# A change to a kernel

A Trainium2 kernel in raw Bass. Each change is traced through the code before it is run; then its result is given, and at the end why.

## The inputs

From the reference program:

~~~python
D_MODEL = 1024
BATCH = 1
SEQ = 256
DEPTH = 2
DEC_BATCH = 1
DEC_SEQ = 32
PAST_LEN = 256
CHUNK = 64
MIX_W = 256
N_BRANCH = 4
NORM_EPS = 1e-6
A_HEADS = 4
A_HEAD = 64
A_DECAY_LORA = 32
A_AAA_LORA = 32
A_GATE_LORA = 64
A_GN_EPS = 64e-5
A_SIZES = (MIX_W, MIX_W, MIX_W, A_DECAY_LORA, A_AAA_LORA, A_GATE_LORA)
A_PROJ = sum(A_SIZES)
B_HEADS = 4
B_HEAD = 64
B_IDX_HEADS = 4
B_IDX_DIM = 32
B_TOPK = 256
B_QBLOCK = 128
B_SIZES = (B_HEADS * B_HEAD, B_HEAD, B_HEAD, B_IDX_HEADS * B_IDX_DIM, B_IDX_DIM, B_IDX_HEADS)
B_PROJ = sum(B_SIZES)
C_GROUPS = 4
C_GROUP_W = MIX_W // C_GROUPS
C_WINDOWS = (2, 4, 8, 16)
C_STATE = max(C_WINDOWS) - 1
D_HEADS = 4
D_KV_HEADS = 2
D_GROUP = D_HEADS // D_KV_HEADS
D_HEAD = 64
WINDOW = 128
D_SIZES = (D_HEADS * D_HEAD, D_KV_HEADS * D_HEAD, D_KV_HEADS * D_HEAD)
D_PROJ = sum(D_SIZES)
GATE_PROJ = N_BRANCH * D_MODEL
TOP_SIZES = (A_PROJ, B_PROJ, MIX_W, D_PROJ, GATE_PROJ)
P_IN = sum(TOP_SIZES)
REL_BUCKETS = 32
REL_MAX_DIST = 128
~~~

The reference program's inputs, by name, type and shape:

~~~text
x_prompt: float32 [1, 256, 1024]
x_sample: float32 [1, 32, 1024]
state_a_shift: float32 [2, 1, 1, 896]
state_a_wkv: float32 [2, 1, 4, 64, 64]
cache_b_k: float32 [2, 1, 256, 64]
cache_b_v: float32 [2, 1, 256, 64]
cache_b_idx: float32 [2, 1, 256, 32]
state_c_pool: float32 [2, 1, 15, 256]
cache_d_k: float32 [2, 1, 128, 2, 64]
cache_d_v: float32 [2, 1, 128, 2, 64]
norm_mix: float32 [2, 1024]
w_in: float32 [2, 1024, 6308]
a_mu: float32 [2, 896]
a_w0: float32 [2, 256]
a_w2: float32 [2, 32, 256]
a_a0: float32 [2, 256]
a_a2: float32 [2, 32, 256]
a_g2: float32 [2, 64, 256]
a_kk: float32 [2, 4, 64]
a_ka: float32 [2, 4, 64]
a_rk: float32 [2, 4, 64]
a_ln_w: float32 [2, 4, 64]
a_ln_b: float32 [2, 4, 64]
b_qn: float32 [2, 64]
b_kn: float32 [2, 64]
c_w: float32 [2, 4, 64, 64]
c_scale: float32 [2, 256]
d_qn: float32 [2, 64]
d_kn: float32 [2, 64]
d_sink: float32 [2, 4]
rel_bias: float32 [32, 8]
w_branch: float32 [2, 4, 256, 1024]
w_out: float32 [2, 1024, 1024]
norm_ffn: float32 [2, 1024]
f_gate: float32 [1, 1024, 2816]
f_up: float32 [1, 1024, 2816]
f_down: float32 [1, 2816, 1024]
router: float32 [1, 1024, 8]
e_gate: float32 [1, 8, 1024, 3584]
e_up: float32 [1, 8, 1024, 3584]
e_down: float32 [1, 8, 3584, 1024]
~~~

## The kernel

This version passes the check below. Parts that the changes do not touch are left out, as marked.

~~~python
from contextlib import ExitStack
import numpy as np
import concourse.bass as bass
from concourse import mybir
F32 = mybir.dt.float32
F32R = mybir.dt.float32r
I32 = mybir.dt.int32
U32 = mybir.dt.uint32
ALU = mybir.AluOpType
ACT = mybir.ActivationFunctionType
AXX = mybir.AxisListType.X
P = 128
D = 1024
KD = D // P
TP, TS = 256, 32
T = TP + TS
L = 2
HD = 64
WIN = 128
CST = 15
CHUNK = 64
BLK = [(0, 128), (128, 128), (256, 32)]
NE = 8
CAP = 128
FF0, FF1 = 2816, 3584
C0 = FF0 // P
C1 = FF1 // P
RING = 4
RAW = 4
# ... lines 30 to 35 stand in the diff
EPS = 1e-6
GN_EPS = 64e-5
INV_SQRT_E = float(np.exp(-0.5))
BANNED = -3.0e38
TAKEN = -3.4e38
TAKEN_LINE = -3.2e38
ZC = CST + TP + CST + TS
CP0, CS0 = CST, CST + TP + CST
JW = 512
RELW = 640
ARENA = 7168
HLO_AT = 1280
SETUP_AT = 6516
ROWS_AT = 3600
REL_COPIES = 16
PAIRS = C1 // 2
UNIT = 2048
SLOTS, HIS = 7, 4
PER_EXPERT = 3 * PAIRS
DOUBLE = 2 * PER_EXPERT
PV = {}
_at = 0
for _name, _n in (("norm_mix", 8), ("norm_ffn", 8), ("a_mu", 7), ("a_w0", 2), ("a_a0", 2), ("a_kk", 2), ("a_ka", 2),
                  ("a_rk", 2), ("a_ln_w", 2), ("a_ln_b", 2), ("c_scale", 2), ("b_qn", 1), ("b_kn", 1), ("d_qn", 1),
                  ("d_kn", 1)):
    PV[_name] = _at
    _at += _n
NPV = _at
CC = {}
_at = 0
for _name, _n in (("ident", 128), ("mean_d", 128), ("sum64", 128), ("twice", 128), ("four", 128),
                  ("upper", 256), ("lower", 128), ("half", 2), ("adm", 384), ("win", 384),
                  ("reset", 288), ("cnt", 32), ("rw", 2), ("before", 128), ("flip", 128), ("ones", 128), ("iota", CAP)):
    CC[_name] = _at
    _at += _n
NCC = _at
ORDER = (2, 0, 3, 1)
LAST = ORDER[3]
SHEETS = [("in", t) for t in range(18)] + [("gate", LAST, d) for d in range(KD)]
for _i in ORDER[0:3]:
    for _half in range(2):
        SHEETS += [("branch", _i, _half)] + [("gate", _i, d) for d in range(4 * _half, 4 * _half + 4)]
SHEETS += [("branch", LAST, 0), ("branch", LAST, 1)] + [("out", d) for d in range(KD)]
SHEET_AT = {k: n for n, k in enumerate(SHEETS)}
assert len(SHEETS) == 3 * MIX
STEPS = [("D", 0, 0, (0, 1, 2), None), ("D", 1, 0, (3, 4, 5), None), ("D", 2, 0, (6, 7), 0),
         ("B", 0, 3, (0, 1, 2), 1), ("B", 1, 3, (3, 4, 5), 2), ("B", 2, 3, (6, 7), None)]
class Seen:
    def __init__(self):
        self.n = {}
    def __call__(self, name, k=1):
        self.n[name] = self.n.get(name, 0) + k
        return self.n[name]
def build(nc, a, o):
    with ExitStack() as ctx:
        total = [0]
        def sb(name, cols, dt=F32):
            total[0] += cols * 4
            return ctx.enter_context(nc.sbuf_tensor(name, [P, cols], dt))
        sems = {}
        class Sems:
            def __getitem__(self, name):
                if name not in sems:
                    sems[name] = ctx.enter_context(nc.semaphore(name))
                return sems[name]
        s = Sems()
        ps = ctx.enter_context(nc.psum_tensor("ps", [P, 8, 512], F32))
        rel_rows_dram = nc.dram_tensor("rel_rows", [8, REL_COPIES * RELW], F32, kind="Internal")
# ... lines 104 to 179 left out
        sig2 = v3(lw_, 2, T)
# ... lines 181 to 265 left out
        def _(sp):
# ... lines 267 to 271 left out
            for l in range(L):
                for j in range(MIX):
# ... lines 274 to 282 left out
                    elif l:
# ... lines 284 to 415 left out
        def _(pe):
# ... lines 417 to 421 left out
            def take(l, key):
                if l == 0 and SHEET_AT[key] < 2:
                    pe.wait_ge(s[("first_sheet_in", "ring_full_0")[SHEET_AT[key]]], 16)
                elif SHEET_AT[key] % 3 == 0:
                    pe.wait_ge(*ring_full_at(44 * l + SHEET_AT[key] // 3))
            def free_upto(first, l, k):
                to_mix = MIX - RING if l == L - 1 else MIX
                done = min(k // 3, to_mix) if freed[0] < to_mix else k // 3
                if done > freed[0]:
                    first.then_inc(s["mix_free" if freed[0] < to_mix else "chunk_free"], done - freed[0])
                    freed[0] = done
# ... lines 433 to 476 left out
            def in_tiles(l, t0, t1):
                for t in range(t0, t1):
# ... lines 479 to 484 left out
                    elif t > RAW + 1:
                        pe.wait_ge(s["in_made"], 14 * l + t - RAW - 1)
                    split_tile(l, ("in", t), t % 2, "in_full")
            def gates_a(l, d0, d1):
                for d in range(d0, d1):
# ... lines 490 to 493 left out
                    split_tile(l, ("gate", LAST, d), d % 2, "ga_full")
# ... lines 495 to 541 left out
                i.then_inc(s["idx_full"], 1)
            def logits(kind, b):
                t0, nt = BLK[b]
                nk = (128, 256)[b] if b < 2 else 0
                for hh in range(4):
                    j, par = hh // 2, hh % 2
                    r = slice(64 * par, 64 * par + 64)
                    q = zq[r, j + (0 if kind == "B" else 3), t0:t0 + nt]
                    k = kdup[r] if kind == "B" else zq[r, 5]
                    kc = kbc[r, :] if kind == "B" else dkc[r, :]
                    if b < 2:
                        i = mm(ps[0:nt, 2 + hh, 0:nk], q, k[:, 0:nk], start=True, stop=True)
                    else:
                        w = 256 if kind == "B" else 128
                        mm(ps[0:nt, 2 + hh, 0:w], q, kc, start=True, stop=True)
                        i = mm(ps[0:nt, 2 + hh, w:w + 32], q, k[:, t0:t0 + nt], start=True, stop=True)
                i.then_inc(s["lg_full"], 1)
            def key_blocks(kind, b):
                if b == 2:
                    return [(0, 128), (128, 128), (256, 32)] if kind == "B" else [(0, 128), (128, 32)]
                return [(0, 128), (128, 128)][:b + 1]
            def turn_probs(kind, b):
                t0, nt = BLK[b]
                pe.wait_ge(s["prob_made"], n("prob_made"))
                for kb, (k0, nk) in enumerate(key_blocks(kind, b)):
                    for hh in range(4):
                        bank = 6 + kb if b < 2 else 6
                        c0 = 128 * hh if b < 2 else 128 * kb + 32 * hh
                        i = nc.tensor.transpose(ps[0:nk, bank, c0:c0 + nt], lg[0:nt, hh, k0:k0 + nk], ident[0:nt, 0:nt])
                i.then_inc(s["pt_full"], 1)
            def weighted(kind, b):
                t0, nt = BLK[b]
                kbs = key_blocks(kind, b)
                pt = PT if b < 2 else PTs
                pe.wait_ge(s["pt_made"], n("pt_made"))
                for hh in range(4):
                    j, par = hh // 2, hh % 2
                    for kb, (k0, nk) in enumerate(kbs):
                        new = b < 2 or kb == len(kbs) - 1
                        if kind == "B":
                            v = vB[0:nk, kb if b < 2 else 2] if new else vbc3[:, kb]
                        else:
                            v = (vD[0:nk, kb if b < 2 else 2] if new else dvc[:, :])[:, 64 * par:64 * par + 64]
                        i = mm(ps[64 * par:64 * par + 64, 2, nt * j:nt * j + nt], v, pt[0:nk, kb, hh, 0:nt],
                               start=(kb == 0), stop=(kb == len(kbs) - 1))
                i.then_inc(s["pv_full"], 1)
            def gate_part(l, br, d, k0, k1):
                done = KD * ORDER.index(br) + d
                key = ("gate", br, d)
                if k0 == 0:
                    if d % 4 == 0:
                        take(l, ("branch", br, d // 4))
                    take(l, key)
                    if done:
                        pe.wait_ge(s["sig_made"], 24 * l + done)
                w = sheet(l, key).rearrange("p (k c) -> p k c", k=KD)
                for k in range(k0, k1):
                    i = mm(ps[:, 0, 0:T], w[:, k, :], h[:, k], start=(k == 0), stop=(k == KD - 1))
                    if k == 0:
                        free_upto(i, l, SHEET_AT[key] - d % 4 - 1)
                if k1 == KD:
                    i.then_inc(s["g_full"], 1)
            def branch_part(l, br, d):
                done = KD * ORDER.index(br) + d
                if br == 0 and d == 0:
                    pe.wait_ge(s["y_0_made"], n("y_0_made"))
                if br == LAST:
# ... lines 609 to 618 stand in the diff
            def first_step(l):
                kind, b, br, tiles, _ = STEPS[0]
                gate_part(l, br, tiles[1], 0, 4)
                pe.wait_ge(s["prep_made"], n("prep_made", 2))
                logits(kind, b)
                gate_part(l, br, tiles[1], 4, 8)
                gate_part(l, br, tiles[2], 0, 8)
                turn_probs(kind, b)
                for d in tiles:
                    branch_part(l, br, d)
                weighted(kind, b)
            def attention(l):
                first_step(l)
                for kind, b, br, tiles, ahead in STEPS[1:]:
                    first, last = tiles[0], tiles[-1]
                    gate_part(l, br, first, 0, 2)
                    pe.wait_ge(s["pv_read"], n("pv_read"))
                    if ahead is not None:
                        index_scores(ahead)
                    gate_part(l, br, first, 2, 5)
                    if ahead is not None:
                        pe.wait_ge(s["idx_read"], n("idx_read"))
                    logits(kind, b)
                    gate_part(l, br, first, 5, 8)
                    branch_part(l, br, first)
                    if len(tiles) == 3:
                        gate_part(l, br, tiles[1], 0, 8)
                        branch_part(l, br, tiles[1])
                        turn_probs(kind, b)
                        gate_part(l, br, last, 0, 8)
                    else:
                        gate_part(l, br, last, 0, 4)
                        keep_busy(7, 8 if kind == "D" else 14)
                        turn_probs(kind, b)
                        gate_part(l, br, last, 4, 8)
                    branch_part(l, br, last)
                    weighted(kind, b)
                pe.wait_ge(s["pv_read"], n("pv_read"))
            def logit_part(l, k):
                if k == 0:
                    pe.wait_ge(s["router_made"], 1)
                pe.wait_ge(s["out_added"], KD * l + k + 1)
                i = mm(ps[0:NE, 7, 0:T], router[:, k, :], x[:, k], start=(k == 0), stop=(k == KD - 1))
                if k == KD - 1:
                    i.then_inc(s["rt_full"], 1)
            def out_tiles(l):
                n("merged", 32 * l + 24 - n("merged", 0))
                for d in range(KD):
                    if d >= 2:
                        pe.wait_ge(s["out_added"], KD * l + d - 1)
                    col_tile(l, ("out", d), 2 + d % 2 if d < 2 else d % 2, "out_full", m, each="merged" if d == 0 else None)
                    if l and d:
                        logit_part(l, d - 1)
                if l:
                    logit_part(l, KD - 1)
            def rwkv_block(l, b):
                tiles = (3 * b, 3 * b + 1, 3 * b + 2)[:3 if b < 2 else 2]
                def fill(q, k0, k1):
                    gate_part(l, 2, tiles[q], k0, k1)
                t0, nt = BLK[b]
                tk = slice(t0, t0 + nt)
                cs = min(CHUNK, nt)
                nch = nt // cs
                levels = 5 if cs == 64 else 4
                def raw(bank, lhs):
                    for hh in range(4):
                        j, r = hh // 2, slice(64 * (hh % 2), 64 * (hh % 2) + 64)
# ... lines 686 to 704 left out
                        for j in range(2):
                            i = nc.tensor.transpose(ps[0:nt, bank, 256 * q + 128 * j:256 * q + 128 * j + 128],
                                                    src[:, j, tk], ident)
                i.then_inc(s["wT_full"], 1)
                fill(0, 2, 4)
                pe.wait_ge(s["P_up"], n("P_up"))
                def square(lv):
                    if lv < levels:
                        for hh in range(4):
                            i = mm(ps[0:nt, 4, nt * hh:nt * hh + nt], LM[0:nt, hh, 0:nt], BM[0:nt, hh, 0, 0:nt],
                                   start=True, stop=True)
                    for hh in range(4):
                        i = mm(ps[0:nt, 5, nt * hh:nt * hh + nt], BM[0:nt, hh, 0, 0:nt], LM[0:nt, hh, 0:nt],
                               start=True, stop=True)
                    i.then_inc(s["XY_full"], 1)
                square(1)
                for lv in range(1, levels + 1):
                    if lv == 3:
                        branch_part(l, 2, tiles[0])
                    fill(0 if lv < 3 else 1, *((4, 6), (6, 8), (0, 2), (2, 4), (4, 6))[lv - 1])
                    if lv == 2:
                        pe.wait_ge(s["T_up"], n("T_up"))
                        for hh in range(4):
                            i = mm(ps[0:nt, 7, 64 * hh:64 * hh + 64], KM[0:nt, hh, 0, 0:nt], TV[0:nt, 64 * hh:64 * hh + 64],
                                   start=True, stop=True)
                        i.then_inc(s["akv_full"], 1)
                    pe.wait_ge(s["Y_up"], n("Y_up"))
                    if lv == 1:
                        pe.wait_ge(s["KM_made"], n("KM_made"))
                    if lv > 1:
                        pe.wait_ge(s["P_up"], n("P_up"))
                    for hh in range(4):
                        i = mm(ps[0:nt, 6, nt * hh:nt * hh + nt], LM[0:nt, hh, 0:nt], Pm[0:nt, hh, 0:nt],
                               start=True, stop=True)
                    i.then_inc(s["PX_full"], 1)
                    if lv < levels:
                        pe.wait_ge(s["X_up"], n("X_up"))
                        square(lv + 1)
                fill(1, *((6, 8) if levels == 5 else (4, 6)))
                pe.wait_ge(s["P_up"], n("P_up"))
                pe.wait_ge(s["akv_up"], n("akv_up"))
                for hh in range(4):
                    i = mm(ps[0:nt, 2, 128 * hh:128 * hh + 128], Pm[0:nt, hh, 0:nt],
                           AV[0:nt, hh].rearrange("p c k -> p (c k)"), start=True, stop=True)
                i.then_inc(s["GH_full"], 1)
                if b < 2:
                    branch_part(l, 2, tiles[1])
                    fill(2, 0, 2)
                else:
                    fill(1, 6, 8)
                pe.wait_ge(s["GH_up"], n("GH_up"))
                for j in range(2):
                    oc = slice(nt * j, nt * j + nt)
                    for par in range(2):
                        mm(ps[64 * par:64 * par + 64, 3, oc], GH[0:nt, 0, 2 * j + par, :], BM[0:nt, 2 * j + par, 1, 0:nt],
                           start=True, stop=False)
                    i = mm(ps[:, 3, oc], ident, AR[:, j, 1, tk], start=False, stop=True)
                i.then_inc(s["QT_full"], 1)
                if b < 2:
                    fill(2, 2, 4)
                else:
                    branch_part(l, 2, tiles[1])
                pe.wait_ge(s["GM_up"], n("GM_up"))
                for c in range(nch):
                    for j in range(2):
                        i = mm(ps[:, 4, 256 * c + 128 * j:256 * c + 128 * j + 128],
                               GM[0:nt, c, 0, 2 * j:2 * j + 2, :].rearrange("p h k -> p (h k)"),
                               TBK[0:nt, 0, 128 * j:128 * j + 128], start=True, stop=True)
# ... lines 773 to 778 stand in the diff
                    si = 2 * b + c if b < 2 else 5
                    if c:
                        pe.wait_ge(s["S_up"], n("S_up"))
                    for j in range(2):
                        jc = slice(128 * j, 128 * j + 128)
                        mm(ps[:, 5, jc], TBK[0:nt, 0, jc], GM[0:nt, c, 1, 2 * j:2 * j + 2, :].rearrange("p h k -> p (h k)"),
                           start=True, stop=False)
                        mm(ps[:, 5, jc], TBK[0:nt, 1, jc], Vm[0:nt, c, jc], start=False, stop=False)
                        i = mm(ps[:, 5, jc], AT[:, c, j, :], SS[:, si, j, :], start=False, stop=True)
                    i.then_inc(s["S_full"], 1)
                    if b < 2 and c == 0:
# ... lines 790 to 795 stand in the diff
                        hh = 2 * j + par
                        out = ps[64 * par:64 * par + 64, 6, oc]
                        mm(out, GH[0:nt, 1, hh, :], BM[0:nt, hh, 1, 0:nt], start=True, stop=False)
                        mm(out, TV[0:nt, 64 * hh:64 * hh + 64], KM[0:nt, hh, 1, 0:nt], start=False, stop=False)
                    for c in range(nch):
                        si = 2 * b + c if b < 2 else 5
                        i = mm(ps[:, 6, nt * j + cs * c:nt * j + cs * c + cs], SS[:, si, j, :], QT[:, j, cs * c:cs * c + cs],
                               start=False, stop=(c == nch - 1))
                i.then_inc(s["O_full"], 1)
            def keep_busy(bank, count):
                for _ in range(count):
                    mm(ps[:, bank, 0:128], SS[:, 0, 0, :], SS[:, 0, 1, :], start=True, stop=True)
            def dense():
# ... lines 809 to 815 stand in the diff
                            z = mm(ps[:, 6 + q, 0:T], slot[:, MIX % RING, q, 128 * k:128 * k + 128], xg[:, k],
                                   start=(k == 0), stop=(k == KD - 1))
                    z.then_inc(s["gu_full"], 1)
                def second_gu():
                    outs = [ps[:, 2 + q, 0:T] for q in range(2)]
                    tile = lambda w, q, k: w[:, room_of(("gate", "up")[q], 1), 128 * k:128 * k + 128]
                    pe.wait_ge(s["gu_hi_made"], 2)
                    for q in range(2):
                        for k in range(KD):
                            if q == 0:
                                pe.wait_ge(s["h_hi_made"], KD + k + 1)
                            mm(outs[q], tile(w_hi, q, k), h_hi[:, k], start=(k == 0), stop=False)
                    pe.wait_ge(s["gu_lo_made"], 2)
                    for q in range(2):
                        for k in range(KD):
                            mm(outs[q], tile(w_lo, q, k), h_hi[:, k], start=False, stop=False)
                    for k in range(KD):
                        pe.wait_ge(s["h_lo_made"], KD + k + 1)
                        for q in range(2):
                            z = mm(outs[q], tile(w_hi, q, k), h_lo[:, k], start=False, stop=(k == KD - 1))
                    z.then_inc(s["gu_full"], 1)
                def sheet_of(kind, c, i, bank):
                    q = kind == "up"
                    r = room_of(kind, i)
                    out = ps[:, bank, 0:T]
                    tile = lambda w, k: w[:, r, 128 * k:128 * k + 128]
                    pe.wait_ge(s["gu_hi_made"], 2 * c + (q - 1))
                    for k in range(KD):
                        mm(out, tile(w_hi, k), h_hi[:, k], start=(k == 0), stop=False)
                    for k in range(KD):
                        mm(out, tile(w_hi, k), h_lo[:, k], start=False, stop=False)
                    pe.wait_ge(s["gu_lo_made"], 2 * c + (q - 1))
                    for k in range(KD):
                        z = mm(out, tile(w_lo, k), h_hi[:, k], start=False, stop=(k == KD - 1))
                    return z
                def gu(c, i):
                    sheet_of("gate", c, i, 2 * (i % 2))
                    sheet_of("up", c, i, 2 * (i % 2) + 1).then_inc(s["gu_full"], 1)
                def last_downs():
                    for c in (C0 - 2, C0 - 1):
                        r, i = room_of("down", c) if c == C0 - 2 else LAST_ROOM, c
                        pe.wait_ge(s["d_lo_made"], c + 1)
                        pe.wait_ge(s["hT_made"], c + 1)
                        for d in range(KD):
                            if c == C0 - 1:
                                pe.wait_ge(s["ffn_added"], KD * (C0 - 2) + d + 1)
                            elif d < 4:
                                pe.wait_ge(s["ffn_added"], KD * c + d - 3)
                            elif d == 6:
                                pe.wait_ge(s["hidden_made"], C0)
                            out, cols = ps[:, LAST_BANK[d], 0:T], slice(128 * d, 128 * d + 128)
                            mm(out, w_hi[:, r, cols], hT_lo[:, i % 2], start=True, stop=False)
                            mm(out, w_lo[:, r, cols], hT_hi[:, i % 2], start=False, stop=False)
                            mm(out, w_hi[:, r, cols], hT_hi[:, i % 2], start=False, stop=True).then_inc(s["down_full"], 1)
                def down(c, i, static):
                    r = room_of("down", i)
                    pe.wait_ge(s["d_lo_made"], c + 1)
                    pe.wait_ge(s["hT_made"], c + 1)
                    for d in range(KD):
                        if not (static and 8 * c + d < 4):
                            pe.wait_ge(s["ffn_added"], 8 * c + d - 3)
                        out, cols = ps[:, 4 + d % 4, 0:T], slice(128 * d, 128 * d + 128)
                        mm(out, w_hi[:, r, cols], hT_lo[:, i % 2], start=True, stop=False)
                        mm(out, w_lo[:, r, cols], hT_hi[:, i % 2], start=False, stop=False)
                        mm(out, w_hi[:, r, cols], hT_hi[:, i % 2], start=False, stop=True).then_inc(s["down_full"], 1)
                raw_gu()
                second_gu()
                down(0, 0, True)
# ... lines 884 to 1031 left out
                pe.wait_ge(s["route_made"], 1)
                pe.wait_ge(s["pad_zero"], 4)
                for w in range(2):
                    pe.wait_ge(s["htm_lo_made"], 3 * w + 3)
                    gather(w, 3 + w)
                for w in range(2):
                    pe.wait_ge(s["hgtm_made"], w + 1)
                    turn_tokens(w, 5 + w)
                for w in range(2):
                    pe.wait_ge(s["hghi_made"], w + 1)
                    pe.wait_ge(s["hglo_made"], w + 1)
                    gate_up(0, w, w, 0, 0)
                expert(0, 0, True, False)
                expert(0, 1, False, False)
                pe.wait_ge(s["npass_made"], 1)
                final = pe.value_load(npass[0:1, 1:2], min_val=3, max_val=11)
                with pe.Fori(1, pe.snap(final - 1), 2) as it2:
                    expert(it2, 0, False, False)
                    expert(it2, 1, False, False)
                    then2 = pe.snap(it2 + 1)
                    expert(then2, 0, False, False)
                    expert(then2, 1, False, False)
                expert(final, 0, False, False)
                expert(final, 1, False, True)
                m0 = pe.snap(final * 16)
                for half in range(2):
                    pe.wait_ge(s["yhi_made"], final * 2 + 2 + half)
                    pe.wait_ge(s["ylo_made"], final * 2 + 2 + half)
                    for d in range(4 * half, 4 * half + 4):
                        if d >= 4:
                            pe.wait_ge(s["moe_added"], m0 + 16 + d - 3)
                        scatter(d, (7, 3, 0, 1)[d % 4])
            def rel_rows():
                pe.wait_ge(s["rel_in"], 32)
                bias = arena[0:32, SETUP_AT + RELW:SETUP_AT + RELW + 8]
                mm(ps[0:8, 2, 0:512], bias, arena[0:32, SETUP_AT:SETUP_AT + 512], start=True, stop=True)
                mm(ps[0:8, 3, 0:128], bias, arena[0:32, SETUP_AT + 512:SETUP_AT + RELW], start=True, stop=True) \
                    .then_inc(s["rel_full"], 1)
            def keep_running(count):
                for _ in range(count):
                    mm(ps[:, 7, 0:128], SS[:, 0, 0, :], SS[:, 0, 1, :], start=True, stop=True)
            pe.wait_ge(s["state_zero"], 1)
            keep_running(22)
            pe.wait_ge(s["const_in"], 16)
            for l in range(L):
                freed[0] = 0
                in_tiles(l, 0, RAW)
                if l == 0:
                    rel_rows()
                in_tiles(l, RAW, 11)
                if l == 0:
                    pe.wait_ge(s["const_rest_in"], 16)
                if l == 0:
                    pe.wait_ge(s["rel_row_made"], 1)
                lora_products()
                in_tiles(l, 11, 12)
                pe.wait_ge(s["lora_read"], n("lora_read"))
                head_sums(t1, 2, "squares_made", "head_full")
                in_tiles(l, 12, 15)
                head_sums(t1, 4, "rk_made", "head_full")
                in_tiles(l, 15, 18)
                gates_a(l, 0, 2)
                pe.wait_ge(s["rwkv_in"], n("rwkv_in"))
                qk_norm()
                gates_a(l, 2, 4)
                pe.wait_ge(s["qk_read"], n("qk_read"))
                pool_products()
                gates_a(l, 4, 8)
# ... lines 1100 to 1109 stand in the diff
                attention(l)
                for d in range(KD):
                    branch_part(l, LAST, d)
                out_tiles(l)
                mm(ps[:, 5, 0:1], ident, const[:, 0:1], start=True, stop=True) \
                    .then_inc(s["chunk_free" if l == L - 1 else "mix_free"], MIX - freed[0])
                if l == 0:
                    dense()
                else:
                    norm_mean(6)
                    keep_busy(0, 8)
                    experts()
        @block.scalar
        def _(act):
            n = Seen()
            fn = nc.scalar.activation
            def norm(name, value, step):
                for k in range(KD):
                    act.wait_ge(s[name], value + step * k)
                    fn(h[:, k], x[:, k], ACT.Square).then_inc(s["sq_made"], 1)
                act.wait_ge(s["root_in"], n("root_in"))
                fn(t288, t288, ACT.Sqrt).then_inc(s["root_made"], 1)
            def sheet_high(l, at):
                act.wait_ge(*ring_full_at(44 * l + at // 3))
                if at >= RAW + 4:
                    old = at - 4
                    if old < 18:
                        act.wait_ge(s["in_full"], 18 * l + old + 1)
                    else:
                        act.wait_ge(s["ga_full"], KD * l + old - 18 + 1)
                fn(wi_hi[:, at % 4], slot[:, (44 * l + at // 3) % RING, at % 3], ACT.Copy).then_inc(s["wihi_made"], 1)
            def h_high(l):
                for k in range(KD):
                    act.wait_ge(s["h_made"], 2 * KD * l + k + 1)
                    fn(hn_hi[:, k], h[:, k], ACT.Copy).then_inc(s["h_hi_made"], 1)
            def in_tiles(l):
                dest = [za[:, t] for t in range(7)] + [zq[:, 0], zq[:, 1], zq[:, 2], zi, zk, None, None, zq[:, 3],
                                                      zq[:, 4], zq[:, 5], zv]
                n("in_full", RAW)
                sheet_high(l, RAW)
                h_high(l)
                for k in range(1, 4):
                    sheet_high(l, RAW + k)
                for t in range(RAW, 18):
                    act.wait_ge(s["in_full"], n("in_full"))
                    if dest[t] is not None:
                        fn(dest[t], ps[:, t % 2, 0:T], ACT.Copy).then_inc(s["in_made"], 1)
                    else:
                        fn(zc[:, t - 12, CP0:CP0 + TP], ps[:, t % 2, 0:TP], ACT.Copy)
                        fn(zc[:, t - 12, CS0:ZC], ps[:, t % 2, TP:T], ACT.Copy).then_inc(s["in_made"], 1)
                    sheet_high(l, t + 4)
                    if t == 8:
                        lora_in()
                    if t == 10:
                        lora_out()
                    if t == 12:
                        kk_root()
                    if t == 13:
                        decays()
                act.wait_ge(s["in_made"], 14 * (l + 1))
                fn(rstd, zq, ACT.Square).then_inc(s["squares_made"], 1)
            def lora_in():
                act.wait_ge(s["zs_made"], n("zs_made", 2) - 1)
                fn(t1[0:32, 0], zs[0:32, 6], ACT.Tanh)
                fn(t1[64:128, 0], zs[64:128, 6], ACT.Sigmoid).then_inc(s["lora_made"], 1)
            def lora_out():
                act.wait_ge(s["lora_full"], n("lora_full"))
                act.wait_ge(s["layer_in"], n("layer_in", 16 * 11))
# ... lines 1178 to 1238 left out
            def sigmoid(l, br, d):
                done = KD * ORDER.index(br) + d
                act.wait_ge(s["g_full"], n("g_full"))
                if done >= 2:
                    act.wait_ge(s["merged"], 32 * l + done - 1)
                fn(sig2[:, done % 2], ps[:, 0, 0:T], ACT.Sigmoid).then_inc(s["sig_made"], 1)
            def attention(l):
                for kind, b, br, tiles, ahead in STEPS:
                    if ahead is not None:
                        index_relu(ahead)
                    if (kind, b) == STEPS[0][0:2]:
# ... lines 1250 to 1295 left out
            def head_norm(l):
                act.wait_ge(s["oc_made"], n("oc_made"))
                fn(t1, oT, ACT.Square).then_inc(s["squares_made"], 1)
                sigmoid(l, STEPS[0][2], STEPS[0][3][0])
# ... lines 1300 to 1465 left out
        def _(dve):
# ... lines 1467 to 1627 left out
                    then(v.tensor_scalar(w, w, TAKEN_LINE, -1e30, ALU.is_gt, ALU.mult))
            def relation(kind, b):
                t0, nt = BLK[b]
                nk = (128, 256, 288 if kind == "B" else 160)[b]
                j0 = (256, 128, 0 if kind == "B" else 128)[b]
                return T_rel[0:nt, (0 if kind == "B" else 4):(4 if kind == "B" else 8), j0:j0 + nk]
            def mask(kind, b):
                t0, nt = BLK[b]
                nk = (128, 256, 288)[b]
                if kind == "B":
                    mk = work[0:nt, 0:nk].unsqueeze(1).to_broadcast([nt, 4, nk])
                elif b < 2:
                    mk = c_("win", nk, nt, 128 * b).unsqueeze(1).to_broadcast([nt, 4, nk])
                else:
                    return
                then(v.tensor_tensor(bm[0:nt, :, 0:nk], relation(kind, b), mk, ALU.add))
            def scores(kind, b):
                t0, nt = BLK[b]
                nk = (128, 256, 288 if kind == "B" else 160)[b]
                rel = relation(kind, b) if (kind, b) == ("D", 2) else bm[0:nt, :, 0:nk]
                dve.wait_ge(s["lg_full"], n("lg_full"))
                z = lg[0:nt, :, 0:nk]
                then(v.scalar_tensor_tensor(z, ps[0:nt, 2:6, 0:nk], 0.125, rel, ALU.mult, ALU.add))
                then(v.tensor_reduce(mx[0:nt], z, AXX, ALU.max))
                if kind == "D":
                    then(v.tensor_tensor(mx[0:nt], mx[0:nt], sink[0:nt, :], ALU.max))
                    then(v.tensor_scalar(nm[0:nt], mx[0:nt], -1.0, None, ALU.mult))
                    v.tensor_tensor(es[0:nt], sink[0:nt, :], nm[0:nt], ALU.add).then_inc(s["lg_made"], 1)
                else:
                    v.tensor_scalar(nm[0:nt], mx[0:nt], -1.0, None, ALU.mult).then_inc(s["lg_made"], 1)
            def probs(kind, b):
                t0, nt = BLK[b]
                nk = (128, 256, 288 if kind == "B" else 160)[b]
                dve.wait_ge(s["exp_made"], n("exp_made"))
                if kind == "D":
                    then(v.tensor_tensor(sm[0:nt], sm[0:nt], es[0:nt], ALU.add))
                then(v.reciprocal(rs[0:nt], sm[0:nt]))
                z = lg[0:nt, :, 0:nk]
                v.tensor_tensor(z, z, rs[0:nt].unsqueeze(2).to_broadcast([nt, 4, nk]), ALU.mult).then_inc(s["prob_made"], 1)
            def attention(l):
                mask("D", 0)
                for i, (kind, b, br, tiles, ahead) in enumerate(STEPS):
                    scores(kind, b)
                    if i == 0:
                        dve.wait_ge(s["root_made"], n("root_made"))
                        then(v.reciprocal(kk, kk))
                        probs(kind, b)
                        then(v.tensor_tensor(oT, oT, kk, ALU.mult))
                        v.tensor_tensor(oT, oT, bonus, ALU.add).then_inc(s["y_0_made"], 1)
                    merge(l, br, tiles[0], tiles[0] + 1)
                    if ahead is not None:
                        index_sums(ahead)
                    if i:
                        probs(kind, b)
                    if ahead is not None:
                        choose(ahead, 0, 4)
                    if len(tiles) == 3:
                        merge(l, br, tiles[1], tiles[1] + 1)
                    if ahead is not None:
                        choose(ahead, 4, 9)
                    if i < 5:
                        mask(*STEPS[i + 1][0:2])
                    merge(l, br, tiles[-1], tiles[-1] + 1)
            def merge(l, br, d0, d1):
                for d in range(d0, d1):
                    k = KD * ORDER.index(br) + d
                    dve.wait_ge(s["br_full"], n("br_full"))
                    if br == LAST:
# ... lines 1696 to 1702 stand in the diff
                        then(v.tensor_tensor(g, g, ps[:, bank, 0:T], ALU.mult))
                        v.tensor_tensor(m[:, d], m[:, d], g, ALU.add).then_inc(s["merged"], 1)
            def rwkv_block(l, b):
                t0, nt = BLK[b]
                cs = min(CHUNK, nt)
                nch = nt // cs
                levels = 5 if nch == 2 else 4
                upper = const[0:nt, CC["upper"]:CC["upper"] + 256].rearrange("p (c t) -> p c t", c=2)[:, :, 0:nt]
                upper4 = upper.unsqueeze(1).to_broadcast([nt, 2, 2, nt])
                def masked(bank, dst):
                    dve.wait_ge(s["wBK_full"], n("wBK_full"))
                    for par in range(2):
                        i = v.tensor_tensor(dst[0:nt, par::2, :, 0:nt],
                                            ps[0:nt, bank + par, 0:4 * nt].rearrange("p (j c t) -> p j c t", j=2, c=2),
                                            upper4, ALU.mult)
                    return i
                masked(2, BM).then_inc(s["BM_made"], 1)
                dve.wait_ge(s["BM_made"], n("BM_made"))
                dve.wait_ge(s["wL_full"], n("wL_full"))
                for par in range(2):
                    v.tensor_tensor(LM[0:nt, par::2, 0:nt], ps[0:nt, 4 + par, 0:2 * nt].rearrange("p (j t) -> p j t", j=2),
                                    c_("lower", nt, nt).unsqueeze(1).to_broadcast([nt, 2, nt]), ALU.mult)
                v.tensor_tensor(Pm[0:nt, :, 0:nt], BM[0:nt, :, 0, 0:nt],
                                ident[0:nt, 0:nt].unsqueeze(1).to_broadcast([nt, 4, nt]), ALU.add).then_inc(s["P_up"], 1)
                n("P_up")
                masked(6, KM).then_inc(s["KM_made"], 1)
                for lv in range(1, levels + 1):
                    dve.wait_ge(s["XY_full"], n("XY_full"))
                    v.tensor_copy(LM[0:nt, :, 0:nt], ps[0:nt, 5, 0:4 * nt].rearrange("p (h t) -> p h t", h=4)) \
                        .then_inc(s["Y_up"], 1)
                    dve.wait_ge(s["PX_full"], n("PX_full"))
                    v.tensor_tensor(Pm[0:nt, :, 0:nt], Pm[0:nt, :, 0:nt],
                                    ps[0:nt, 6, 0:4 * nt].rearrange("p (h t) -> p h t", h=4), ALU.add) \
                        .then_inc(s["P_up"], 1)
                    n("P_up")
                    if lv == 3:
                        merge(l, 2, 3 * b, 3 * b + 1)
                dve.wait_ge(s["GH_up"], n("GH_up"))
                for c in range(nch):
                    if nch == 2:
                        i = v.tensor_scalar(GM[0:nt, c], GH[0:nt], c_("half", 1, nt, c), None, ALU.mult)
                    else:
                        i = v.tensor_copy(GM[0:nt, c], GH[0:nt])
                i.then_inc(s["GM_up"], 1)
                merge(l, 2, 3 * b + 1, 3 * b + 2)
                dve.wait_ge(s["AT_full"], n("AT_full"))
                v.tensor_tensor(AT[:, 0:nch].rearrange("p c j k -> p (c j) k"),
                                ps[:, 4, 0:256 * nch].rearrange("p (c k) -> p c k", c=2 * nch),
                                ident.unsqueeze(1).to_broadcast([P, 2 * nch, P]), ALU.add).then_inc(s["AT_up"], 1)
                for c in range(nch):
                    so = 2 * b + c + 1 if b < 2 else 6
                    te = t0 + cs * (c + 1) - 1
                    dve.wait_ge(s["S_full"], n("S_full"))
                    for j in range(2):
                        i = v.scalar_tensor_tensor(SS[:, so, j, :], ps[:, 5, 128 * j:128 * j + 128], W[:, j, te:te + 1],
                                                   c_("sum64", 128), ALU.mult, ALU.mult)
                    i.then_inc(s["S_up"], 1)
                if b < 2:
                    merge(l, 2, 3 * b + 2, 3 * b + 3)
            def head_norm():
                dve.wait_ge(s["head_full"], n("head_full"))
                v.scalar_tensor_tensor(oT, ps[:, 2:4, 0:T], -1.0 / HD, oT, ALU.mult, ALU.add).then_inc(s["oc_made"], 1)
                dve.wait_ge(s["head_full"], n("head_full"))
                v.tensor_scalar(kk, ps[:, 4:6, 0:T], 1.0 / HD, GN_EPS, ALU.mult, ALU.add).then_inc(s["var_eps"], 1)
                then(v.tensor_tensor(oT, oT, gate_g, ALU.mult))
                prep()
            def add_out(number):
# ... lines 1770 to 2011 left out
            for l in range(L):
# ... lines 2013 to 2048 left out
                merge(l, LAST, 0, 8)
# ... lines 2050 to 2098 left out
def kernel(**inputs):
# ... lines 2100 to 2116 left out
    for l in range(L):
# ... lines 2118 to 2128 left out
        for n, key in enumerate(SHEETS):
            if key[0] == "in":
                mix[l, n] = cols(tiles[key[1]])[0]
            elif key[0] == "gate":
                c0 = 2212 + D * key[1] + P * key[2]
                mix[l, n] = cols(w[:, c0:c0 + P])[0]
            elif key[0] == "branch":
# ... lines 2136 to 2214 left out
~~~

## The check

Each version is built for the chip and then run in the instruction-level simulator with its race detector on. The run must end, and the outputs must be finite and agree with the reference within bounds. A version can fail by a data race, a semaphore race, a deadlock, NaN or inf, wrong values, a read of memory that it has not written, or a refusal by the build. The simulator fills memory that was never written with NaN and refuses most reads of bytes that still belong to an earlier tile.

## Change 1, to the kernel above

~~~diff
--- before.py
+++ after.py
@@ -30,6 +30,7 @@
 RAW_BANK = (4, 6, 7, 1)
 LAST_BANK = (4, 5, 6, 7, 0, 1, 2, 3)
 LAST_ROOM = 1
+FIRST_BANK = (1, 7, 1)
 NSPLIT = 26
 MIX = 22
 SEL_P, SEL_S = 64, 72
@@ -609,10 +610,13 @@
                     if d % 4 == 0:
                         take(l, ("branch", br, d // 4))
                     pe.wait_ge(s["merged"], 32 * l + done - (d > 0))
+                elif br == STEPS[0][2] and d in (1, 2):
+                    if d == 2:
+                        pe.wait_ge(s["merged"], 32 * l + done - 1)
                 elif done:
                     pe.wait_ge(s["merged"], 32 * l + done)
                 w = sheet(l, ("branch", br, d // 4)).rearrange("p (d k c) -> p d k c", d=4, k=2)
-                bank = d % 2 if br == LAST else 1
+                bank = d % 2 if br == LAST else FIRST_BANK[d] if br == STEPS[0][2] and d in STEPS[0][3] else 1
                 for k in range(2):
                     i = mm(ps[:, bank, 0:T], w[:, d % 4, k, :], y[br][:, k], start=(k == 0), stop=(k == 1))
                 i.then_inc(s["br_full"], 1)
@@ -773,6 +777,8 @@
                 i.then_inc(s["AT_full"], 1)
                 if b < 2:
                     fill(2, 4, 6)
+                else:
+                    gate_part(l, 0, 0, 0, 2)
                 pe.wait_ge(s["AT_up"], n("AT_up"))
                 pe.wait_ge(s["QT_up"], n("QT_up"))
                 for c in range(nch):
@@ -790,6 +796,8 @@
                         fill(2, 6, 8)
                 if b < 2:
                     branch_part(l, 2, tiles[2])
+                else:
+                    gate_part(l, 0, 0, 2, 3)
                 for j in range(2):
                     oc = slice(nt * j, nt * j + nt)
                     for par in range(2):
@@ -809,7 +817,7 @@
                 def raw_gu():
                     pe.wait_ge(*ring_full_at(MIX))
                     for k in range(KD):
-                        if k == KD // 2:
+                        if k == 2:
                             norm_mean(5)
                         pe.wait_ge(s["xg_made"], n("xg_made"))
                         for q in range(2):
@@ -1100,10 +1108,10 @@
                 pe.wait_ge(s["y_2_made"], n("y_2_made"))
                 for b in range(3):
                     rwkv_block(l, b)
-                gate_part(l, 0, 0, 0, 3)
+                gate_part(l, 0, 0, 3, 4)
                 pe.wait_ge(s["O_up"], n("O_up"))
                 head_sums(oT, 2, None, "head_full")
-                gate_part(l, 0, 0, 3, 8)
+                gate_part(l, 0, 0, 4, 8)
                 pe.wait_ge(s["S_up"], n("S_up"))
                 head_sums(t1, 4, "squares_made", "head_full")
                 attn_prep()
@@ -1696,7 +1704,7 @@
                         g, bank = gate_a[:, d], d % 2
                     else:
                         dve.wait_ge(s["sig_made"], n("sig_made"))
-                        g, bank = sig2[:, k % 2], 1
+                        g, bank = sig2[:, k % 2], FIRST_BANK[d] if br == STEPS[0][2] and d in STEPS[0][3] else 1
                     if br == 2:
                         v.tensor_tensor(m[:, d], g, ps[:, bank, 0:T], ALU.mult).then_inc(s["merged"], 1)
                     else:
~~~

### Trace

1. The diff, in order.
- `FIRST_BANK = (1, 7, 1)`: a new constant.
- `branch_part`: for `br == STEPS[0][2]` (0) and d in (1, 2), d=1 loses its `merged` wait and d=2 waits for `32 * l + done - 1`. The output bank is `FIRST_BANK[d]` for branch 0, d in 0..2.
- `rwkv_block`, b=2: `gate_part(l, 0, 0, 0, 2)` after `AT_full`, and `gate_part(l, 0, 0, 2, 3)` before the O products (bank 0; `sig_made`, ring, `mix_free`/`chunk_free`).
- `raw_gu`: `norm_mean(5)` runs at k=2 instead of k=4.
- Layer loop: the gate ranges become (3, 4) and (4, 8).
- DVE `merge`: the bank expression follows `FIRST_BANK`.

2. Do the writer and reader name the same bank? `ORDER = (2, 0, 3, 1)`, so branch 0 has done = 8 + d and LAST = 1. PE takes `d % 2` for LAST, FIRST_BANK for branch 0 with d in (0, 1, 2), else 1. DVE has the same conditional in its non-LAST arm. d=0: 1/1; d=1: 7/7; d=2: 1/1; d=3: 1/1; branch 3: 1/1. The tuple has three entries and `STEPS[0][3]` is (0, 1, 2), so no index leaves it.

3. Bank 1 reuse.
- d=0 reaches `elif done` and waits for `merged >= 32l + 8`, so all eight merges of branch 2 have read it.
- d=2 waits for 32l + 9. The ninth `merged` comes from the last instruction of the d=0 merge, behind `then(v.tensor_tensor(g, g, ps[:, bank, 0:T], ALU.mult))`, so bank 1 has been read.
- d=3 waits for 32l + 11, so the d=2 read is over.

The reduced count is exactly the number needed.

4. Bank 7 for d=1, with no wait of its own: what was there before? In the rwkv block bank 7 held KM (read by `masked(6, KM)`, closed by `KM_made`) and the `akv` product (closed by `akv_up`, waited before `GH_full`). `head_sums(oT, 2, ...)` and `head_sums(t1, 4, ...)` have readers in banks 2:4 and 4:6. The D, 0 logits use banks 2..5. `turn_probs("D", 0)` has one key block, so it writes bank 6 alone. The body of `attn_prep` is left out; PE waits for two `prep_made` before the logits, and its bank use cannot be read here. The printed readers of bank 7 are all over before d=1 is written.

5. Who writes bank 7 next? `turn_probs("D", 1)` has two key blocks, the second in bank 7. Before it, step 1 runs `branch_part(l, 0, 3)`, which waits for `merged >= 32l + 11`; the d=1 merge is the tenth. `keep_busy(7, 8)` comes later still, in step 2. While DVE reads bank 7 for d=1, PE can write bank 1 (d=2), bank 2 (`weighted`) and bank 0 (next gate). These are other banks, so no collision of the kind the Trainium skill's PSUM page describes arises.

6. Was the dropped wait at d=1 covering another operand? d=1 reads `y[0]`, released by the `y_0_made` wait at d=0 on the same engine, and sheet ("branch", 0, 0), taken in `gate_part` d=0. `sig2` reuse is guarded in ACT: `act.wait_ge(s["merged"], 32 * l + done - 1)`. `weighted` overwrites bank 2, whose logits were read before `prob_made`, waited in `turn_probs`. Nothing else hung on it.

7. Counts on `br_full`: PE may now be two ahead of DVE. The increments all come from PE matmuls, which complete in program order, and DVE waits for 1, 2, 3, ... in turn. A later increment cannot stand in for an earlier one.

8. Does the first step still proceed? The gate for d=2 waits for `sig_made` 24l + 10, whose sigmoid (done=9) needs `merged` 32l + 8. Sigmoid d=2 needs 32l + 9, from merge d=0, which needs branch d=0. PE issues that after `turn_probs` without needing sigmoid d=2. Branch d=2 needs only merge d=0. No cycle.

9. The gate moved into rwkv b=2. nt=32 gives levels 4. Gate 6 ends with `fill(0, 6, 8)` at lv 2; branch 6 runs at lv 3; gate 7 runs (0, 2), (2, 4), (4, 6), then (6, 8) after `GH_full`; branch 7 follows `QT_full`. All of branch 2 is therefore issued before the new call. Pieces 0-2, 2-3, 3-4, 4-8 cover k=0..7 once, with start at 0 and stop plus `g_full` at 7.

10. Does the earlier `sig_made >= 24l + 8` wait deadlock? The eighth sigmoid is for d=7 of branch 2. The ACT block is left out, but DVE runs `merge(l, 2, 3 * b + 1, 3 * b + 2)`, which waits on that sigmoid, before it waits for `AT_full` and gives `AT_up`. PE already could not pass `AT_up` without it, and `AT_full` is posted before the new call. So the sigmoid cannot depend on any PE work after the call. Closed.

11. Does anything touch bank 0 between the pieces? AT is bank 4, S bank 5, O bank 6, head sums 2..5. A `start=True` there clears other banks' bits only. The sigmoid of bank 0 waits for `g_full`.

12. Ring accounting: SHEETS gives 18 in, 8 gates, then branch(2, 0) at 26, branch(2, 1) at 31, branch(0, 0) at 36, gate(0, 0) at 37. `take` on 36 waits for chunk 12, which uses the slot of chunk 8. The second half of branch 2 already freed 31 // 3 = 10 chunks, so 12 can load. The new call's first matmul frees to 36 // 3 = 12, chunks 10 and 11 (sheets 30..35), all consumed by step 9; PE matmuls complete in order. The layer 1 limit of 18 is not reached.

13. `norm_mean(5)` at k=2: can anything need raw matmuls 2 and 3 first? Only the last matmul has `z.then_inc(s["gu_full"], 1)`; the ones inside signal nothing, so no engine can wait for them individually. All `out_tiles` work is issued earlier, so the squares can finish. Bank 5 is apart from 6 and 7, and PE has just written it with the `ident` product. The bodies of `norm_mean` and of the `xg` producer are left out; no printed line makes them depend on k=2 or 3.

14. Weighing: the riskiest new access is branch 0, d=1 into bank 7 without a wait. Earlier printed readers close through `KM_made` and `akv_up`, the later writer through `merged >= 32l + 11` in `branch_part(l, 0, 3)`. The remaining doubt is in unseen bodies (`attn_prep`, the copy of the transposed probabilities). No fault was found on the printed lines, so the version should pass.

Verdict before the run: it passes the check (chance of passing: 86 in 100).

### Result

The version passed the check. It also gave the right result on a Trainium2 chip.

## Why change 1 passed

A near version failed with a data race:

~~~text
PsumBankConflict: PSUM bank conflict (core 0): PE WRITE(ps) and the earlier DVE READ(ps) both use PSUM bank 3, partitions 0-31, and nothing orders them: the earlier instruction is DVE instruction #216 and engine PE is only synchronized with DVE instructions through #215.
Prior Instruction I-17967 : DVE TensorTensor wait:S[sig_made]>=10 out=[dt.float32@log_decay_set+288:[[576, 128], [1, 288]]] in=[dt.float32@log_decay_set+288:[[576, 128], [1, 288]], dt.float32@ps_set+1536:[[4096, 128], [1, 288]]] op=AluOpType.mult  update:S[dve_step]++1
[cut]
~~~

From that version to this one:

~~~diff
--- before.py
+++ after.py
@@ -31,5 +31,5 @@
 LAST_BANK = (4, 5, 6, 7, 0, 1, 2, 3)
 LAST_ROOM = 1
-FIRST_BANK = (1, 3, 4)
+FIRST_BANK = (1, 7, 1)
 NSPLIT = 26
 MIX = 22
@@ -611,5 +611,8 @@
                         take(l, ("branch", br, d // 4))
                     pe.wait_ge(s["merged"], 32 * l + done - (d > 0))
-                elif done and not (br == STEPS[0][2] and d in (1, 2)):
+                elif br == STEPS[0][2] and d in (1, 2):
+                    if d == 2:
+                        pe.wait_ge(s["merged"], 32 * l + done - 1)
+                elif done:
                     pe.wait_ge(s["merged"], 32 * l + done)
                 w = sheet(l, ("branch", br, d // 4)).rearrange("p (d k c) -> p d k c", d=4, k=2)
~~~

The weak place is the branch 0, d=1 product. The wait that covered its read, 32l + 10 at d=2, is gone in both versions, so PE can run on while DVE still reads it.

In the near version that product sat in bank 3. The named read matches the d=1 merge: `sig_made>=10`, `sig2` slot 1, offset 1536 = 3 × 512. PE's next bank-3 write in the printed code is `logits("D", 1)`, which writes `ps[0:nt, 2 + hh, 0:nk]`. The gate for d=3 waits for `sig_made` 24l + 11; that sigmoid needs only `merged` 32l + 9, the d=0 merge. This fits "only synchronized with DVE instructions through #215". The 32l + 11 wait for d=3 comes after those logits.

`FIRST_BANK = (1, 7, 1)` removes the overlap: logits use banks 2 to 5. Bank 7 is next written by `turn_probs("D", 1)`, after `branch_part(l, 0, 3)` has waited for 32l + 11, which covers the tenth merge. Bank 1 is reused at d=2 only after `pe.wait_ge(s["merged"], 32 * l + done - 1)`, or 32l + 9.

The deciding rule is in the message and the Trainium skill's PSUM page: two engines' accesses to one bank and quadrant must be ordered, reads included. A chip run of the near version: not run.

The trace in hindsight. The forecast was right. Steps 3 and 5 decided it: bank 1 is closed by 32l + 9, bank 7 by 32l + 11 before the next `turn_probs`. Step 5's list, "bank 1 (d=2), bank 2 (`weighted`) and bank 0 (next gate)", is incomplete: `logits("D", 1)` in banks 2 to 5 can also run during that read, and in the near version that is the next write to bank 3. Bank 7 lies outside it, so the conclusion stands. Steps 4, 10 and 13 leaned in part on left-out bodies (`attn_prep`, the ACT block, `norm_mean`). The pass settles those doubts for the simulator, and the correct chip result agrees.

To carry over. When a wait before a PSUM write is dropped by moving the product to another bank, find the next PE write to that bank and check that a wait before it covers the reader's own count, not merely the previous reader's.
